# A change to a kernel

A Trainium2 kernel in raw Bass for eight cores. Each change is traced through the code before it is run; then its result is given, and at the end why.

## The inputs

From the reference program:

~~~python
D_MODEL = 1024
BATCH = 1
SEQ = 1024
DEPTH = 1
CHUNK = 64
D_MIX = D_MODEL
D_CONV = D_MIX // 2
CONV_WIDTH = 3
N_HEADS = 8
HEAD_DIM = (D_MIX - D_CONV) // N_HEADS
D_ATTN = N_HEADS * HEAD_DIM
ROT_DIM = HEAD_DIM // 4
ROPE_THETA = 500000.0
IDX_HEADS = 4
IDX_DIM = 64
IDX_ROT_DIM = IDX_DIM // 4
INDEX_TOPK = 256
Q_BLOCK = 128
EPS = 1e-6
SPLIT_SIZES = (
    D_CONV, D_CONV, D_CONV, D_CONV,
    D_ATTN, D_ATTN, D_ATTN, D_ATTN,
    IDX_HEADS * IDX_DIM, IDX_DIM, IDX_HEADS,
)
PROJ_DIM = sum(SPLIT_SIZES)
kernel_name = "hybrid_shortconv_dsa_sandwich"
_drawn_inputs = setup_inputs
def setup_inputs(seed: int = 0) -> dict:
    key = jax.random.key(seed)
    ks = jax.random.split(key, 7)
    x = jax.random.normal(ks[0], (BATCH, SEQ, D_MODEL), jnp.float32)
    norm_pre_g = 1.0 + 0.05 * jax.random.normal(ks[1], (DEPTH, D_MODEL), jnp.float32)
    w_in = jax.random.normal(ks[2], (DEPTH, D_MODEL, PROJ_DIM), jnp.float32) * (D_MODEL ** -0.5)
    conv_w = jax.random.normal(ks[3], (DEPTH, CONV_WIDTH, D_CONV), jnp.float32) * (CONV_WIDTH ** -0.5)
    w_out = jax.random.normal(ks[4], (DEPTH, D_MIX, D_MODEL), jnp.float32) * (D_MIX ** -0.5)
    norm_post_g = 1.0 + 0.05 * jax.random.normal(ks[5], (DEPTH, D_MODEL), jnp.float32)
    return {"x": x, "norm_pre_g": norm_pre_g, "w_in": w_in, "conv_w": conv_w,
            "w_out": w_out, "norm_post_g": norm_post_g}
def setup_inputs(seed=0):
    import zlib
    import numpy as np
    out = dict(_drawn_inputs(seed))
    spreads = {}
    factors = {}
    for name, (base, spread) in spreads.items():
        noise = np.random.default_rng([zlib.crc32(name.encode()), seed]).standard_normal(out[name].shape)
        drawn = base * np.exp(spread * noise) if base else spread * noise
        out[name] = __import__('jax').numpy.asarray(drawn.astype(out[name].dtype))
    for name, factor in factors.items():
        out[name] = (out[name] * factor).astype(out[name].dtype)
    return out
~~~

## The kernel

This version passes the check below. Parts that the changes do not touch are left out, as marked.

~~~python
from contextlib import ExitStack
import numpy as np
import concourse.bass as bass
from concourse import mybir
F32 = mybir.dt.float32
F32R = mybir.dt.float32r
BF16 = mybir.dt.bfloat16
I32 = mybir.dt.int32
I16 = mybir.dt.int16
U16 = mybir.dt.uint16
ALU = mybir.AluOpType
ACT = mybir.ActivationFunctionType
CORES = 8
P = 128
SEQ, DM = 1024, 1024
TILES = SEQ // P
KB = DM // P
HALF = 512
CHUNK = 64
TOPK = 256
HEADS, HD = 8, 64
IH = 4
ROT = 16
RH = ROT // 2
DC = 512
CB = DC // P
TAPS = 3
HALO = TAPS - 1
OWN = P + HALO
IQC = IH * HD + IH
PAIRS = HEADS // 2
BIG = 3.0e38
ADMIT, REFUSE = 3.4028235e38, -3.3895314e38
EPS = 1e-6
SCALE = HD ** -0.5
IDX_SCALE = (HD ** -0.5) * (IH ** -0.5)
BITS = 16
RANK0 = 2.0 * TOPK
WARM_UP = 8
K_UNITS = (0, 1, 6, 7)
Q_BLOCK, H_BLOCK, C_BLOCK, ZA_BLOCK, ZC_BLOCK, B_BLOCK = range(6)
BLOCK_COL = {"q": 4 * DC, "h": 0, "c": 2 * DC, "zc": 3 * DC, "b": DC, "za": 7 * DC}
Q_UNITS = tuple(range(2, 6))
V_UNITS = tuple(range(8, 12))
OWN_UNITS = {0: Q_UNITS, **{b: tuple(range(8 + 4 * b, 12 + 4 * b)) for b in range(1, 6)}}
OUT_UNITS = tuple(range(32, 40))
CONV_UNITS = OWN_UNITS[H_BLOCK] + OWN_UNITS[C_BLOCK]
RING = 5
FIRST_TAIL = V_UNITS[-1] + 2
TAIL_PLACES = (6, 3, 4, 0, 1, 2, 5)
FIRST = 2 * P
def steps(text):
    names = [(word.rstrip(".0123456789"), word) for word in text.split()]
    return [(name, *(int(n) for n in word[len(name):].split(".") if n)) for name, word in names]
SP_STEPS = steps("""w13 w14 w15 w16 w17 w18 w19 w20 w21 w22 w23 w24 w25 w26 w27 w28 w29 w30 w31 w32 w33 w34 w35 w36 w37 xr w38 w39""")
PE_STEPS = steps("""W1.0 W1.1 W1.2 W1.3 W2.0 W2.1 W2.2 W2.3 S0 W3.0 S1 W3.1 S2 T0 W3.2 W3.3 S3 T1 O0 W4.0 S4 W4.1 O1 W4.2 T2 W4.3 S5
T3 W5.0 W5.1 T4 O2 W5.2 O3 W5.3 S6 T5 Y S7 O4 T6 F0 O5 F1 T7 F2 O6 F3 O7 F4 F5 F6 F7""")
ACT_STEPS = steps("""v5 v6 v7 h20 h21 h22 h23 h24 h25 h26 e0 e1 h27 t0 e2 ta h28 t1 o0 h29 e3 h30 o1
h31 t2 h32 tc e4 t3 h33 h34 e5 o2 t4 h35 o3 h36 h37 t5 y e6 o4 h38 t6 e7 o5 t7 h39 o6 o7""")
DVE_STEPS = steps("""v5 v6 v7 hx u m0 m1 m2 p0 ga r0 r1 r2 m3 p1 o0 r3 cv o1 m4 p2 gz m5 p3 r4 r5 o2 p4 o3 gb m6 yq p5 y
r6 m7 o4 p6 o5 r7 p7 o6 o7""")
POOL_UNITS = tuple(range(20, 40))
TASKS = {2: ["Q"], 6: ["H11"], 13: ["R4", "R5"], 14: ["R6", "R7"], 16: ["V0", "B"], 18: ["V1"], 20: ["V2"], 23: ["V3"],
         25: ["K0"], 26: ["K1"], 27: ["V4"], 28: ["K2"], 29: ["K3"]}
V_BANK = (0, 1, 2, 3, 4, 5, 6, 7)
IDX_BANKS = (0, 1, 2)
CONV_BANK = {H_BLOCK: 0, C_BLOCK: 4}
LOGITS = [(h, n) for h in range(IH) for n in range(2)]
def build(nc, t_in, out):
    ctx = ExitStack()
    base = [(nc.sbuf_base + 63) // 64 * 64]
    size = {F32: 4, F32R: 4, BF16: 2, I32: 4}
    def place(name, shape, dt, at=None):
        n = (size[dt] * int(np.prod(shape[1:])) + 31) // 32 * 32
        off = base[0] if at is None else at
        if at is None:
            base[0] += n
        assert off + n <= nc.sbuf_usable_end, (name, off, n, nc.sbuf_usable_end)
        return nc.alloc_sbuf_tensor_at(name, shape, dt, offset=off), off, off + n
    def sem(name):
        return ctx.enter_context(nc.semaphore(name))
    with ctx:
        xh, X, _ = place("xh", [P, KB, SEQ], F32R)
        xl, o_xl, x_end = place("xl", [P, KB, SEQ], F32R)
        xraw, _, _ = place("xraw", [P, KB, SEQ], F32, o_xl)
        KH, o_KH, _ = place("KH", [P, PAIRS, SEQ], F32R)
        KL, o_KL, _ = place("KL", [P, PAIRS, SEQ], F32R)
        rotG, _, _ = place("rotG", [P, SEQ], F32, o_KH + (PAIRS - 1) * 4 * SEQ)
        rotX, _, _ = place("rotX", [P, SEQ], F32, o_KH + (PAIRS - 2) * 4 * SEQ)
        Kf, _, _ = place("Kf", [P, PAIRS, SEQ], F32, o_KL)
        sq, _, e = place("sq", [P, 2, SEQ], F32, o_KL)
        diag, _, _ = place("diag", [P, TILES, P], F32, o_KL)
        sqsum, _, e = place("sqsum", [P, SEQ], F32, e)
        xrow, _, e = place("xrow", [P, DM], F32, e)
        VP, o_V, _ = place("VP", [P, TILES, HEADS, 2, HD], F32R)
        wlo, o_wlo, _ = place("wlo", [P, RING, 2 * HALF], F32R)
        wraw, _, _ = place("wraw", [P, RING, 2 * HALF], F32, o_wlo)
        whi, _, _ = place("whi", [P, RING, 2 * HALF], F32R)
        ident, _, _ = place("ident", [P, P], F32)
        ones, _, _ = place("ones", [P, P], F32)
        rbc, o_rbc, _ = place("rbc", [P, SEQ], F32)
        bias, _, _ = place("bias", [P, SEQ], BF16, o_rbc)
        xo, o_xo, _ = place("xo", [P, 2, KB, P], F32R)
        xoh, xol = xo[:, 0, :, :], xo[:, 1, :, :]
        xg, _, _ = place("xg", [P, KB, OWN], F32)
        rotC, o_rot, _ = place("rotC", [P, SEQ], F32)
        rotS, _, _ = place("rotS", [P, SEQ], F32)
        QTh, _, _ = place("QTh", [P, PAIRS, P], F32R)
        QTl, _, _ = place("QTl", [P, PAIRS, P], F32R)
        key, o_key, _ = place("key", [P, SEQ], F32)
        kd, o_kd, _ = place("kd", [P, SEQ], F32)
        halo_row, _, _ = place("halo_row", [P, DM], F32, o_key)
        sqj, _, _ = place("sqj", [P, DM], F32, o_kd)
        x_first, _, _ = place("x_first", [P, SEQ], F32, o_kd)
        kt, _, _ = place("kt", [P, SEQ], I32, o_kd)
        adm2, _, _ = place("adm2", [P, SEQ], F32, o_kd)
# ... lines 117 to 120 left out
        def small(name, n):
            return place(name, [P, n], F32)[0]
        gp = small("gp", KB)
        taps, _, _ = place("taps", [P, CB, TAPS], F32)
# ... lines 125 to 128 left out
        half_rstd, half_rstd2, halo_rstd2 = small("half_rstd", 1), small("half_rstd2", 1), small("halo_rstd2", 1)
# ... lines 130 to 133 left out
        nmax, rsum, rinv = small("nmax", HEADS), small("rsum", HEADS), small("rinv", HEADS)
        sso, stdo, rstdo = small("sso", 4), small("stdo", 1), small("rstdo", 1)
        r1, r2 = small("r1", HEADS * RH), small("r2", HEADS * RH)
        wi2, _, e = place("wi2", [P, KB, P], F32R, o_V)
        kiraw, _, e = place("kiraw", [P, KB, HD], F32, e)
        iqh, o_iqh, e = place("iqh", [P, KB, IQC], F32R, e)
        iql, o_iql, e = place("iql", [P, KB, IQC], F32R, e)
        sq_third, _, _ = place("sq_third", [P, SEQ], F32, o_iqh)
        squares = (sq[:, 0, :], sq[:, 1, :], sq_third[:])
        iqraw, _, _ = place("iqraw", [P, KB, IQC], F32, o_iql)
        kk, o_kk, e = place("kk", [P, SEQ], F32, e)
        assert e <= o_V + (TILES - 1) * 2 * 4 * DC
        ks, _, _ = place("ks", [P, SEQ], F32, o_KL + (PAIRS - 1) * 4 * SEQ)
        kc, _, _ = place("kc", [P, SEQ], F32, o_kd)
        kiH, _, e = place("kiH", [P, SEQ], F32R, o_V)
        rl, _, e = place("rl", [P, 2, HALF], F32, e)
        adm, _, e = place("adm", [P, SEQ], F32, e)
        qiH, _, e = place("qiH", [P, IH, P], F32R, e)
        qiL, _, e = place("qiL", [P, IH, P], F32R, e)
        iq, _, e = place("iq", [P, (IH + 1) * HD], F32, e)
        last_v = o_V + (TILES - 1) * 2 * 4 * DC
        assert e <= o_kk
        qs, _, _ = place("qs", [P, DC], F32, last_v)
        mE, o_mE, o_mC = place("mE", [P, SEQ], F32, o_V + (TILES - 2) * 2 * 4 * DC)
        junk, _, _ = place("junk", [P, SEQ], BF16, o_mE)
        mC, _, _ = place("mC", [P, SEQ], F32, o_mC)
        Pr, o_Pr, e = place("Pr", [P, 2, SEQ], F32, X)
        PT, o_PT, e = place("PT", [P, 2, TILES, 2, P], F32R, e)
        hT, _, e = place("hT", [P, CB, OWN], F32, e)
        u, _, e = place("u", [P, CB, OWN], F32, e)
        cv, _, e = place("cv", [P, CB, P], F32, e)
        cv1, _, e = place("cv1", [P, CB, P], F32, e)
        cv2, _, e = place("cv2", [P, CB, P], F32, e)
        tz, _, e = place("tz", [P, DC], F32, e)
        gz, _, e = place("gz", [P, DC], F32, e)
        ga, _, e = place("ga", [P, DC], F32, e)
        yc, _, e = place("yc", [P, CB, P], F32, e)
        yf, _, e = place("yf", [P, PAIRS, P], F32, e)
        other, _, e = place("other", [P, 2, P], F32, e)
        yTh, _, e = place("yTh", [P, KB, P], F32R, e)
        yTl, _, e = place("yTl", [P, KB, P], F32R, e)
        assert e <= x_end
        oS, _, e = place("oS", [P, DM], F32, o_Pr)
        sqo, _, e = place("sqo", [P, DM], F32, e)
        xr, _, _ = place("xr", [P, DM], F32, o_xo)
        gP, _, _ = place("gP", [P, DM], F32, o_xo + 4 * DM)
        banks = ctx.enter_context(nc.psum_tensor("banks", [P, 8, HALF], F32))
        pb = [banks[:, b, :] for b in range(8)]
        names = """gp_loaded tables_loaded xo_loaded halo_loaded own_loaded adm_loaded adm2_loaded taps_loaded xr_loaded gP_loaded
            ki_swapped stored consts_ready ident_ready x_hi x_lo wi_hi wi_lo iqw_hi iqw_lo
            w_hi w_lo xg_ready xo_hi xo_lo squares own_squares sq_step first_hi first_lo std_ready rstd_ready own_rstd
            sums_psum diag_ready rbc_psum rbc_ready ki_psum ki_tmp ki_sum ki_raw ki_rope ki_hi ki_lo iq_psum iq_ready iq_rope qiT_psum qi_hi qi_lo
            logit_psum relu_ready key_step cand_ready below_ready search_step kd_ready sel_step bias_ready
            k_half k_psum k_raw k_gathered k_rope k_hi k_lo own_unit own_psum q_ready q_rope qT_psum qT_hi qT_lo v_psum v_unit v_hi v_lo
            r2_built r2_psum r2_ready h_ready u_ready conv_step tz_ready gated y_conv ga_ready s_psum s_masked p_ready t_psum
            t_hi t_lo p_inv ga_scaled o_psum o_other o_step o_summed y_attn gzT_psum yc_hi yc_lo ya_hi ya_lo out_unit out_psum out_sq out_step out_std out_scaled out_ready""".split()
        S = {n: sem(n) for n in names}
        x_loaded = [sem(f"x_loaded{k}") for k in range(KB)]
        x_first_loaded = [sem(f"x_first_loaded{n}") for n in range(2)]
        ki_w_loaded = [sem(f"ki_w_loaded{a}") for a in range(2)]
        iq_w_loaded = [sem(f"iq_w_loaded{a}") for a in range(2)]
        unit_loaded = [sem(f"unit_loaded{a}") for a in range(len(TAIL_PLACES))]
        k_back = [sem(f"k_back{a}") for a in range(PAIRS)]
        def v_parts(t):
            split = VP[:, t, :, :, :].rearrange("p (g r) s d -> p g (r s) d", r=2)
            return split[:, :, 0:4:3, :], split[:, :, 1:3, :]
        def v_psum(t):
            return pb[V_BANK[t]].rearrange("p (g s d) -> p g s d", s=2, d=HD)
        block = ctx.enter_context(nc.Block())
        def released(n):
            if n in K_UNITS:
                half, second = divmod(K_UNITS.index(n), 2)
                return (S["k_psum"], 4 * half + 4) if second else (S["k_half"], half + 1)
            if n in V_UNITS:
                return (S["v_unit"], n - V_UNITS[0] + 1) if n < V_UNITS[-1] else (S["v_psum"], TILES)
            if n in OUT_UNITS:
                return S["out_unit"], n - OUT_UNITS[0] + 1
            b, j = next((b, us.index(n)) for b, us in OWN_UNITS.items() if n in us)
            return (S["own_unit"], 3 * b + j + 1) if j < 3 else (S["own_psum"], b + 1)
        def place_of(n):
            return n % RING if n < FIRST_TAIL else TAIL_PLACES[(n - FIRST_TAIL) % len(TAIL_PLACES)]
        def unit_raw(n):
            a = place_of(n)
            return wraw[:, a, :] if a < RING else more_raw[a - RING][:]
        def unit_lo(n):
            a = place_of(n)
            return wlo[:, a, :] if a < RING else more_lo[a - RING][:]
        def unit_hi(n):
            a = place_of(n)
            return whi[:, a, :] if a < RING else more_hi[a - RING][:]
        def unit_is_hi(n):
            return S["w_hi"], sum(1 for m in range(n + 1) if m not in CONV_UNITS)
        def unit_is_split(n):
            return S["w_lo"], sum(1 for m in range(n + 1) if m not in CONV_UNITS)
        def unit_arrived(n):
            return unit_loaded[place_of(n)], 16 * sum(1 for m in range(n + 1) if place_of(m) == place_of(n))
        @block.sync
        def _(sp):
            def load_unit(n):
                if place_of(n) >= RING and n < FIRST_TAIL + len(TAIL_PLACES):
                    sp.wait_ge(*((S["bias_ready"], 1) if place_of(n) == RING else (S["k_rope"], 3)))
                elif n >= RING:
                    sp.wait_ge(*released(max(m for m in range(n) if place_of(m) == place_of(n))))
                sp.dma_start(unit_raw(n), t_in["units"][n]).then_inc(unit_loaded[place_of(n)], 16)
            def load_x(k):
                sp.dma_start(xraw[:, k, :], t_in["xT"][k]).then_inc(x_loaded[k], 16)
            with nc.allow_non_contiguous_dma(reason="small tables"):
                sp.dma_start(x_first[:, 0:HALF], t_in["xT"][0][:, 0:HALF]).then_inc(x_first_loaded[0], 16)
                sp.dma_start(gp[:], t_in["gains"]).then_inc(S["gp_loaded"], 16)
                sp.dma_start(kiraw[:, 0:4, :], t_in["w_ki"][:, 0:4, :]).then_inc(ki_w_loaded[0], 16)
                sp.dma_start(x_first[:, HALF:SEQ], t_in["xT"][0][:, HALF:SEQ]).then_inc(x_first_loaded[1], 16)
                load_unit(0)
                for k in (1, 2, 3):
                    load_x(k)
                sp.dma_start(kiraw[:, 4:8, :], t_in["w_ki"][:, 4:8, :]).then_inc(ki_w_loaded[1], 16)
                load_unit(1)
                for k in (4, 5, 6, 7):
                    load_x(k)
                sp.dma_start(xg[:], t_in["own_T"]).then_inc(S["xo_loaded"], 16)
                for a in range(2):
                    sp.dma_start(iqraw[:, 4 * a:4 * a + 4, :], t_in["w_iq"][:, 4 * a:4 * a + 4, :]).then_inc(iq_w_loaded[a], 16)
# ... lines 255 to 270 left out
                def gather_k(b):
                    sp.wait_ge(S["k_raw"], 2 * b + 2)
                    for r in range(2):
                        to, of = 2 * ROT * b + ROT * r, HD * r
                        sp.dma_start(rotG[to:to + ROT, :], Kf[of:of + ROT, b, :]).then_inc(S["k_gathered"], 16)
                        sp.dma_start(rotX[to:to + RH, :], Kf[of + RH:of + ROT, b, :]).then_inc(S["k_gathered"], 16)
                        sp.dma_start(rotX[to + RH:to + ROT, :], Kf[of:of + RH, b, :]).then_inc(S["k_gathered"], 16)
                def scatter_k(b):
                    sp.wait_ge(S["k_rope"], 3)
                    for r in range(2):
                        of, to = 2 * ROT * b + ROT * r, HD * r
                        sp.dma_start(Kf[to:to + ROT, b, :], rotG[of:of + ROT, :]).then_inc(k_back[b], 16)
# ... lines 283 to 305 left out
        def _(pool):
            g = nc.gpsimd
            g.memset(ident[:], 0.0).then_inc(S["ident_ready"], 1)
            g.memset(ones[:], 1.0)
            g.memset(ss[:], 1.0)
            g.memset(eps[:], EPS)
            g.memset(zero[:], 0.0).then_inc(S["consts_ready"], 1)
            pool.wait_ge(S["ident_ready"], 1)
            g.affine_select(out=ident[:], in_=ident[:], compare_op=ALU.not_equal, fill=1.0, base=0,
                            pattern=[[-1, P]], channel_multiplier=1).then_inc(S["ident_ready"], 1)
            def split_unit(n):
                pool.wait_ge(*unit_is_hi(n))
                g.tensor_tensor(unit_lo(n), unit_raw(n), unit_hi(n).bitcast(F32), ALU.subtract).then_inc(S["w_lo"], 1)
            pool.wait_ge(*unit_is_hi(0))
            g.tensor_tensor(wlo[:, 0, FIRST:], wraw[:, 0, FIRST:], whi[:, 0, FIRST:].bitcast(F32), ALU.subtract).then_inc(S["w_lo"], 1)
            split_unit(1)
            pool.wait_ge(S["xo_loaded"], 16)
            pool.wait_ge(S["gp_loaded"], 16)
            g.tensor_tensor(xg[:], xg[:], gp[:].unsqueeze(2).to_broadcast((P, KB, OWN)), ALU.mult).then_inc(S["xg_ready"], 1)
            pool.wait_ge(S["xo_hi"], 1)
            g.tensor_tensor(xol, xg[:, :, HALO:OWN], xoh.bitcast(F32), ALU.subtract).then_inc(S["xo_lo"], 1)
            def rotate_k():
                pool.wait_ge(S["tables_loaded"], 64)
                pool.wait_ge(S["k_gathered"], 16 * 6 * PAIRS)
                g.tensor_tensor(rotX[:], rotX[:], rotS[:], ALU.mult).then_inc(S["k_rope"], 1)
                g.tensor_tensor(rotG[:], rotG[:], rotC[:], ALU.mult).then_inc(S["k_rope"], 1)
                pool.wait_ge(S["k_rope"], 2)
                g.tensor_tensor(rotG[:], rotG[:], rotX[:], ALU.add).then_inc(S["k_rope"], 1)
            def rest_of_k(b):
                pool.wait_ge(S["k_hi"], b + 1)
                g.tensor_tensor(KL[:, b, :], Kf[:, b, :], KH[:, b, :].bitcast(F32), ALU.subtract).then_inc(S["k_lo"], 1)
            for n in range(2, 11):
                split_unit(n)
            split_unit(11)
            rotate_k()
            for b in range(PAIRS):
                rest_of_k(b)
            for n in POOL_UNITS:
                split_unit(n)
        @block.tensor
        def _(pe):
            mm = nc.tensor.matmul
            def three(acc, lh, ll, rh, rl_, first, last):
                mm(acc, lh, rh, start=first, stop=False)
                mm(acc, lh, rl_, start=False, stop=False)
                return mm(acc, ll, rh, start=False, stop=last)
            def k_job(cb, n, k, unit, kk_):
                wh = unit_hi(unit).rearrange("p (k c) -> p k c", k=4)[:, kk_, (cb % 2) * P:(cb % 2 + 1) * P]
                wl = unit_lo(unit).rearrange("p (k c) -> p k c", k=4)[:, kk_, (cb % 2) * P:(cb % 2 + 1) * P]
                cols = slice(n * HALF, (n + 1) * HALF)
                return three(pb[3 + 2 * (cb % 2) + n], wh, wl, xh[:, k, cols], xl[:, k, cols], k == 0, k == KB - 1)
# ... lines 357 to 397 left out
            def own_unit(b, j, bank):
                n = OWN_UNITS[b][j]
                pe.wait_ge(*unit_is_split(n))
                hi, lo = unit_hi(n), unit_lo(n)
                for kk_ in range(2):
                    k = 2 * j + kk_
                    cols = slice(kk_ * HALF, (kk_ + 1) * HALF)
                    i = three(pb[bank], xoh[:, k, :], xol[:, k, :], hi[:, cols], lo[:, cols], k == 0, k == KB - 1)
                i.then_inc(S["own_unit"] if j < 3 else S["own_psum"], 1)
            def conv_unit(b, j):
                n = OWN_UNITS[b][j]
                pe.wait_ge(*unit_arrived(n))
                for k in (2 * j, 2 * j + 1):
                    for cb in range(CB):
                        cols = slice((k % 2) * HALF + cb * P, (k % 2) * HALF + (cb + 1) * P)
                        i = mm(pb[CONV_BANK[b] + cb][:, 0:OWN], unit_raw(n)[:, cols], xg[:, k, :], start=(k == 0), stop=(k == KB - 1))
                i.then_inc(S["own_unit"] if j < 3 else S["own_psum"], 1)
# ... lines 415 to 480 left out
            for kind, *at in PE_STEPS:
# ... lines 482 to 498 left out
                if kind == "S":
# ... lines 500 to 508 left out
                    for n in range(2):
                        cols = slice(n * HALF, (n + 1) * HALF)
                        i = three(pb[b0 + n], QTh[r:r + HD, blk, :], QTl[r:r + HD, blk, :], KH[r:r + HD, blk, cols], KL[r:r + HD, blk, cols], True, True)
                    i.then_inc(S["s_psum"], 1)
                if kind == "T":
                    pe.wait_ge(S["p_ready"], a + 1)
                    if a == 0:
                        pe.wait_ge(S["h_ready"], 1)
                    for hf in range(2):
                        if a >= 1:
                            pe.wait_ge(S["t_lo"], a)
                        for jj in range(4):
                            j = 4 * hf + jj
                            i = nc.tensor.transpose(pb[2 + hf][:, jj * P:(jj + 1) * P], Pr[:, a % 2, j * P:(j + 1) * P], ident[:])
                        i.then_inc(S["t_psum"], 1)
                if kind == "O":
                    pe.wait_ge(S["t_lo"], a + 1)
                    if a % 2:
                        pe.wait_ge(S["o_summed"], a)
                    elif a:
                        pe.wait_ge(S["y_attn"], a // 2)
                    else:
                        pe.wait_ge(S["u_ready"], 1)
                        pe.wait_ge(S["v_lo"], TILES)
                    for j in range(TILES):
                        i = mm(pb[4][:, 0:2 * P], VP[:, j, a, :, :].rearrange("p s d -> p (s d)"),
                               PT[:, a % 2, j, :, :].rearrange("p s r -> p (s r)"), start=(j == 0), stop=(j == TILES - 1))
                    if a % 2:
                        pe.wait_ge(S["ga_scaled"], a + 1)
                        i = nc.tensor.transpose(pb[4][:, 2 * P:3 * P], ga[:, (a // 2) * P:(a // 2 + 1) * P], ident[:])
                    i.then_inc(S["o_psum"], 1)
                if kind == "Y":
                    pe.wait_ge(S["gated"], 3)
                    for b in range(CB):
                        i = nc.tensor.transpose(pb[7][:, b * P:(b + 1) * P], gz[:, b * P:(b + 1) * P], ident[:])
                    i.then_inc(S["gzT_psum"], 1)
                if kind == "F":
                    n = OUT_UNITS[a]
                    if a == 0:
                        pe.wait_ge(S["s_masked"], HEADS - 1)
                    pe.wait_ge(S["yc_lo"] if a < 4 else S["ya_lo"], 1 if a < 4 else a - 3)
                    pe.wait_ge(*unit_is_split(n))
                    for hf in range(2):
# ... lines 552 to 558 left out
        def _(act):
            A = nc.scalar.activation
            def round_unit(n):
                act.wait_ge(*unit_arrived(n))
                A(unit_hi(n), unit_raw(n), ACT.Copy).then_inc(S["w_hi"], 1)
            nc.scalar.preload_act_table(ACT.Sqrt)
            act.wait_ge(S["gp_loaded"], 16)
            def round_ki(a):
                act.wait_ge(ki_w_loaded[a], 16)
                A(wi2[:, 4 * a:4 * a + 4, 0:HD], kiraw[:, 4 * a:4 * a + 4, :], ACT.Copy).then_inc(S["wi_hi"], 1)
# ... lines 569 to 664 left out
            def count(step, src):
                act.wait_ge(S["cand_ready"], step + 1 + (step >= BITS))
                A(junk[:, HALF:SEQ], src, ACT.Sign, scale=-1.0, bias=cand[:], accum_out=below[:]).then_inc(S["below_ready"], 1)
# ... lines 668 to 682 left out
            for kind, *at in ACT_STEPS:
# ... lines 684 to 691 left out
                if kind == "tc":
                    act.wait_ge(S["own_psum"], ZC_BLOCK + 1)
                    act.wait_ge(S["gated"], 1)
                    A(tz[:], pb[7], ACT.Tanh, scale=half_rstd[:]).then_inc(S["tz_ready"], 1)
                if kind == "e":
                    act.wait_ge(S["s_masked"], a + 1)
                    A(Pr[:, a % 2, :], Pr[:, a % 2, :], ACT.Exp, bias=nmax[:, a:a + 1], scale=-1.0, accum_out=rsum[:, a:a + 1]).then_inc(S["p_ready"], 1)
                if kind == "t":
                    if a >= 2:
                        act.wait_ge(S["o_psum"], a - 1)
                    act.wait_ge(S["t_psum"], 2 * a + 2)
                    A(PT[:, a % 2, :, 0, :], banks[:, 2:4, :].rearrange("p b (j s) -> p (b j) s", s=P), ACT.Copy).then_inc(S["t_hi"], 1)
                if kind == "o":
                    r, o = HD * (a % 2), HD * (1 - a % 2)
                    act.wait_ge(S["o_psum"], a + 1)
                    if a >= 2:
                        act.wait_ge(S["o_summed"], a - 1)
                    A(other[r:r + HD, 0, :], pb[4][o:o + HD, 0:P], ACT.Copy).then_inc(S["o_other"], 1)
                if kind == "y":
                    act.wait_ge(S["y_conv"], 1)
                    A(yTh[:, 0:CB, :], yc[:], ACT.Copy).then_inc(S["yc_hi"], 1)
            nc.scalar.preload_act_table(ACT.Sqrt)
            act.wait_ge(S["t_lo"], HEADS)
            act.wait_ge(S["ya_lo"], PAIRS)
            for n in range(2):
                act.wait_ge(S["out_psum"], n + 1)
                A(sqo[:, n * HALF:(n + 1) * HALF], pb[n], ACT.Square, accum_out=sso[:, n:n + 1]).then_inc(S["out_sq"], 1)
            act.wait_ge(S["out_step"], 1)
            A(stdo[:], sso[:, 2:3], ACT.Sqrt, bias=eps[:], scale=1.0 / DM).then_inc(S["out_std"], 1)
            act.wait_ge(S["out_ready"], 2)
            nc.scalar.dma_start(out[:, HALF:DM], oS[:, HALF:DM]).then_inc(S["stored"], 16)
        @block.vector
        def _(dve):
            V = nc.vector
# ... lines 726 to 740 left out
            def rest_of_ki(a):
                dve.wait_ge(S["wi_hi"], a + 1)
                V.tensor_tensor(wi2[:, 4 * a:4 * a + 4, HD:P], kiraw[:, 4 * a:4 * a + 4, :], wi2[:, 4 * a:4 * a + 4, 0:HD].bitcast(F32), ALU.subtract).then_inc(S["wi_lo"], 1)
            def rest_of_x(k, raw, cols):
                return V.scalar_tensor_tensor(xl[:, k, cols], raw, gp[:, k:k + 1], xh[:, k, cols].bitcast(F32), ALU.mult, ALU.subtract)
# ... lines 746 to 791 left out
            def scale_k(j):
                b, n = divmod(j, 2)
                cols = slice(n * HALF, (n + 1) * HALF)
                dve.wait_ge(S["k_psum"], j + 1)
                if j == 0:
                    dve.wait_ge(S["rbc_psum"], 2)
                    dve.wait_ge(S["own_squares"], 2)
                V.tensor_tensor(Kf[:, b, cols], pb[3 + 2 * (b % 2) + n], rbc[:, cols], ALU.mult).then_inc(S["k_raw"], 1)
            def rest_of_v(t):
                hi, lo = v_parts(t)
                dve.wait_ge(S["v_hi"], t + 1)
                for s in range(2):
                    i = V.scalar_tensor_tensor(lo[:, :, s, :], v_psum(t)[:, :, s, :], rstd[:, t:t + 1], hi[:, :, s, :].bitcast(F32), ALU.mult, ALU.subtract)
                i.then_inc(S["v_lo"], 1)
# ... lines 806 to 825 left out
            V.tensor_scalar(r2_diag[:, HALO:OWN], ident[:], own, own, ALU.mult, ALU.mult).then_inc(S["r2_built"], 1)
            V.tensor_scalar(r2_diag[:, 0:HALO], ident[:, 0:HALO], halo_rstd2[:], None, ALU.mult).then_inc(S["r2_built"], 1)
# ... lines 828 to 830 left out
            KEY_STEP = S["key_step"]
# ... lines 832 to 847 left out
            def task(s):
                if s[0] == "R":
                    scale_k(int(s[1:]))
                if s[0] == "V":
                    rest_of_v(int(s[1:]))
                if s[0] == "Q":
                    dve.wait_ge(S["qT_hi"], 1)
                    V.tensor_tensor(QTl[:].rearrange("p b s -> p (b s)"), pb[7], QTh[:].bitcast(F32).rearrange("p b s -> p (b s)"), ALU.subtract).then_inc(S["qT_lo"], 1)
            SM = S["search_step"]
# ... lines 857 to 888 left out
            dve.wait_ge(*last)
            V.tensor_scalar(mE[:], key[:], cand[:], None, ALU.is_equal).then_inc(st, 1)
            dve.wait_ge(st, at + 1)
            V.tensor_tensor_scan(mC[:], mE[:], zero[:].to_broadcast((P, SEQ)), RANK0, ALU.add, ALU.add).then_inc(st, 1)
            dve.wait_ge(st, at + 2)
            dve.wait_ge(S["below_ready"], 2 * BITS + 1)
            V.tensor_scalar(need[:], mC[:, SEQ - 1:SEQ], below[:], 0.5, ALU.add, ALU.mult).then_inc(st, 1)
            dve.wait_ge(st, at + 3)
            V.scalar_tensor_tensor(mE[:], mC[:], need[:], mE[:], ALU.is_le, ALU.mult).then_inc(st, 1)
            dve.wait_ge(st, at + 4)
            V.scalar_tensor_tensor(mE[:], key[:], cand[:], mE[:], ALU.is_le, ALU.subtract).then_inc(st, 1)
            dve.wait_ge(st, at + 5)
            dve.wait_ge(S["adm2_loaded"], 16)
            V.scalar_tensor_tensor(bias[:], mE[:], -BIG, adm2[:], ALU.mult, ALU.min).then_inc(S["bias_ready"], 1)
            CS = S["conv_step"]
            for kind, *at in DVE_STEPS:
                a = at[0] if at else None
                if kind == "v":
                    rest_of_v(a)
                if kind == "hx":
                    dve.wait_ge(S["own_psum"], H_BLOCK + 1)
                    dve.wait_ge(S["r2_ready"], 1)
                    V.tensor_tensor(hT[:], banks[:, 0:CB, 0:OWN], r2b[:].unsqueeze(1).to_broadcast((P, CB, OWN)), ALU.mult).then_inc(S["h_ready"], 1)
                if kind == "u":
                    dve.wait_ge(S["own_psum"], C_BLOCK + 1)
                    dve.wait_ge(S["h_ready"], 1)
                    V.tensor_tensor(u[:], banks[:, CB:2 * CB, 0:OWN], hT[:], ALU.mult).then_inc(S["u_ready"], 1)
                if kind == "cv":
                    dve.wait_ge(S["taps_loaded"], 16)
                    dve.wait_ge(S["u_ready"], 1)
                    for tap, to in ((2, cv), (1, cv1), (0, cv2)):
                        V.tensor_tensor(to[:], u[:, :, tap:tap + P], taps[:, :, tap:tap + 1].to_broadcast((P, CB, P)), ALU.mult).then_inc(CS, 1)
                    dve.wait_ge(CS, 2)
                    V.tensor_tensor(cv[:], cv[:], cv1[:], ALU.add).then_inc(CS, 1)
                    dve.wait_ge(CS, 4)
                    V.tensor_tensor(cv[:], cv[:], cv2[:], ALU.add).then_inc(CS, 1)
                if kind == "ga":
                    dve.wait_ge(S["tz_ready"], 1)
                    V.scalar_tensor_tensor(ga[:], tz[:], 1.0, pb[7], ALU.add, ALU.mult).then_inc(S["gated"], 1)
                    dve.wait_ge(S["gated"], 1)
                    V.tensor_scalar(ga[:], ga[:], half_rstd[:], None, ALU.mult).then_inc(S["ga_ready"], 1)
                if kind == "gz":
                    dve.wait_ge(S["tz_ready"], 2)
                    V.scalar_tensor_tensor(gz[:], tz[:], 1.0, pb[7], ALU.add, ALU.mult).then_inc(S["gated"], 1)
                if kind == "gb":
                    dve.wait_ge(S["own_psum"], B_BLOCK + 1)
                    dve.wait_ge(S["gated"], 2)
                    V.scalar_tensor_tensor(gz[:], pb[7], half_rstd2[:], gz[:], ALU.mult, ALU.mult).then_inc(S["gated"], 1)
                if kind == "m":
                    b0 = 5 * (a % 2)
                    dve.wait_ge(S["s_psum"], a + 1)
                    if a == 0:
                        dve.wait_ge(S["bias_ready"], 1)
                    if a >= 2:
                        dve.wait_ge(S["t_psum"], 2 * (a - 1))
                    V.tensor_tensor_reduce(Pr[:, a % 2, :], banks[:, b0:b0 + 2, :].rearrange("p b s -> p (b s)"), bias[:],
                                           -SCALE, BIG, ALU.add, ALU.min, nmax[:, a:a + 1]).then_inc(S["s_masked"], 1)
                if kind == "r":
                    mine = slice(a * HD, (a + 1) * HD)
                    dve.wait_ge(S["p_ready"], a + 1)
                    V.reciprocal(rinv[:, a:a + 1], rsum[:, a:a + 1]).then_inc(S["p_inv"], 1)
                    dve.wait_ge(S["ga_ready"], 1)
                    dve.wait_ge(S["p_inv"], a + 1)
                    V.tensor_scalar(ga[:, mine], ga[:, mine], rinv[:, a:a + 1], None, ALU.mult).then_inc(S["ga_scaled"], 1)
                if kind == "p":
                    dve.wait_ge(S["t_hi"], a + 1)
                    V.tensor_tensor(PT[:, a % 2, :, 1, :], banks[:, 2:4, :].rearrange("p b (j s) -> p (b j) s", s=P),
                                    PT[:, a % 2, :, 0, :].bitcast(F32), ALU.subtract).then_inc(S["t_lo"], 1)
                if kind == "o":
                    rows = slice(HD * (a % 2), HD * (a % 2) + HD)
                    pair = a // 2
                    dve.wait_ge(S["o_other"], a + 1)
                    V.tensor_tensor(other[rows, 1, :], pb[4][rows, 0:P], other[rows, 0, :], ALU.add).then_inc(S["o_step"], 1)
                    dve.wait_ge(S["o_step"], a + 1)
                    V.tensor_tensor(yf[rows, pair, :], pb[4][rows, P:2 * P], other[rows, 1, :], ALU.add).then_inc(S["o_summed"], 1)
                    if a % 2:
                        dve.wait_ge(S["o_summed"], a + 1)
                        V.tensor_tensor(yf[:, pair, :], yf[:, pair, :], pb[4][:, 2 * P:3 * P], ALU.mult).then_inc(S["y_attn"], 1)
                        dve.wait_ge(S["y_attn"], pair + 1)
                        V.tensor_copy(yTh[:, 4 + pair, :], yf[:, pair, :]).then_inc(S["ya_hi"], 1)
                        dve.wait_ge(S["ya_hi"], pair + 1)
                        V.tensor_tensor(yTl[:, 4 + pair, :], yf[:, pair, :], yTh[:, 4 + pair, :].bitcast(F32), ALU.subtract).then_inc(S["ya_lo"], 1)
                if kind == "yq":
                    dve.wait_ge(S["gzT_psum"], 1)
                    dve.wait_ge(CS, 5)
                    V.tensor_tensor(yc[:].rearrange("p b s -> p (b s)"), pb[7], cv[:].rearrange("p b s -> p (b s)"), ALU.mult).then_inc(S["y_conv"], 1)
                if kind == "y":
                    dve.wait_ge(S["yc_hi"], 1)
                    V.tensor_tensor(yTl[:, 0:CB, :], yc[:], yTh[:, 0:CB, :].bitcast(F32), ALU.subtract).then_inc(S["yc_lo"], 1)
            dve.wait_ge(S["gP_loaded"], 16)
            dve.wait_ge(S["xr_loaded"], 16)
            for n in range(2):
                cols = slice(n * HALF, (n + 1) * HALF)
                dve.wait_ge(S["out_sq"], n + 1)
                if n == 1:
                    V.tensor_tensor(sso[:, 2:3], sso[:, 0:1], sso[:, 1:2], ALU.add).then_inc(S["out_step"], 1)
                V.tensor_tensor(oS[:, cols], pb[n], gP[:, cols], ALU.mult).then_inc(S["out_scaled"], 1)
            dve.wait_ge(S["out_std"], 1)
# ... lines 987 to 989 left out
            for n in range(2):
                cols = slice(n * HALF, (n + 1) * HALF)
                V.scalar_tensor_tensor(oS[:, cols], oS[:, cols], rstdo[:], xr[:, cols], ALU.mult, ALU.add).then_inc(S["out_ready"], 1)
def kernel(x, norm_pre_g, w_in, conv_w, w_out, norm_post_g):
    import concourse.bacc as bacc
# ... lines 995 to 1009 left out
    units = keys[0] + blocks[0] + keys[1] + [u for b in blocks[1:] for u in b]
# ... lines 1011 to 1032 left out
    aps = {n: nc.dram_tensor(n, a.shape, mybir.dt.from_np(a.dtype), kind="ExternalInput").ap() for n, a in maps[0].items()}
    out = nc.dram_tensor("out", (P, DM), F32, kind="ExternalOutput").ap()
# ... lines 1035 to 1038 left out
~~~

## The check

Each version is built for the chip and then run in the instruction-level simulator with its race detector on. The run must end, and the outputs must be finite and agree with the reference within bounds. A version can fail by a data race, a semaphore race, a deadlock, NaN or inf, wrong values, a read of memory that it has not written, or a refusal by the build. The simulator fills memory that was never written with NaN and refuses most reads of bytes that still belong to an earlier tile.

## Change 1, to the kernel above

~~~diff
--- before.py
+++ after.py
@@ -46,22 +46,25 @@
 OUT_UNITS = tuple(range(32, 40))
 CONV_UNITS = OWN_UNITS[H_BLOCK] + OWN_UNITS[C_BLOCK]
 RING = 5
-FIRST_TAIL = V_UNITS[-1] + 2
-TAIL_PLACES = (6, 3, 4, 0, 1, 2, 5)
+FIRST_TAIL = CONV_UNITS[-1] + 1
+CONV_PLACES = (2, 3, 4, 0)
+TAIL_PLACES = (6, 1, 5, 2, 3, 4, 0)
 FIRST = 2 * P
 def steps(text):
     names = [(word.rstrip(".0123456789"), word) for word in text.split()]
     return [(name, *(int(n) for n in word[len(name):].split(".") if n)) for name, word in names]
-SP_STEPS = steps("""w13 w14 w15 w16 w17 w18 w19 w20 w21 w22 w23 w24 w25 w26 w27 w28 w29 w30 w31 w32 w33 w34 w35 w36 w37 xr w38 w39""")
+SP_STEPS = steps("""w13 w20 w14 w15 w16 w17 w18 w19 w21 w22 w23 w24 w25 w26 w27 w28 w29 w30 w31 w32 w33 w34 w35 w36 w37 xr w38 w39""")
 PE_STEPS = steps("""W1.0 W1.1 W1.2 W1.3 W2.0 W2.1 W2.2 W2.3 S0 W3.0 S1 W3.1 S2 T0 W3.2 W3.3 S3 T1 O0 W4.0 S4 W4.1 O1 W4.2 T2 W4.3 S5
 T3 W5.0 W5.1 T4 O2 W5.2 O3 W5.3 S6 T5 Y S7 O4 T6 F0 O5 F1 T7 F2 O6 F3 O7 F4 F5 F6 F7""")
-ACT_STEPS = steps("""v5 v6 v7 h20 h21 h22 h23 h24 h25 h26 e0 e1 h27 t0 e2 ta h28 t1 o0 h29 e3 h30 o1
-h31 t2 h32 tc e4 t3 h33 h34 e5 o2 t4 h35 o3 h36 h37 t5 y e6 o4 h38 t6 e7 o5 t7 h39 o6 o7""")
-DVE_STEPS = steps("""v5 v6 v7 hx u m0 m1 m2 p0 ga r0 r1 r2 m3 p1 o0 r3 cv o1 m4 p2 gz m5 p3 r4 r5 o2 p4 o3 gb m6 yq p5 y
+ACT_STEPS = steps("""v5 v6 v7 h21 h22 h23 h24 h25 h26 e0 e1 h27 t0 e2 ta h28 t1 g0 o0 h29 e3 g1 h30 o1
+h31 t2 g2 h32 tc e4 t3 g3 h33 h34 e5 o2 t4 g4 h35 o3 h36 h37 t5 g5 e6 o4 h38 t6 g6 e7 o5 t7 g7 h39 o6 o7""")
+DVE_STEPS = steps("""v5 v6 v7 hx u m0 m1 m2 p0 ga r0 r1 m3 p1 o0 r2 r3 o1 m4 p2 gz m5 p3 r4 r5 o2 p4 o3 gb m6 p5 yq
 r6 m7 o4 p6 o5 r7 p7 o6 o7""")
 POOL_UNITS = tuple(range(20, 40))
+CONV_AFTER = 27
 TASKS = {2: ["Q"], 6: ["H11"], 13: ["R4", "R5"], 14: ["R6", "R7"], 16: ["V0", "B"], 18: ["V1"], 20: ["V2"], 23: ["V3"],
-         25: ["K0"], 26: ["K1"], 27: ["V4"], 28: ["K2"], 29: ["K3"]}
+         25: ["K0"], 26: ["K1"], 27: ["V4"], 28: ["K2"], 29: ["K3"],
+         30: ["H20"]}
 V_BANK = (0, 1, 2, 3, 4, 5, 6, 7)
 IDX_BANKS = (0, 1, 2)
 CONV_BANK = {H_BLOCK: 0, C_BLOCK: 4}
@@ -95,7 +98,8 @@
         VP, o_V, _ = place("VP", [P, TILES, HEADS, 2, HD], F32R)
         wlo, o_wlo, _ = place("wlo", [P, RING, 2 * HALF], F32R)
         wraw, _, _ = place("wraw", [P, RING, 2 * HALF], F32, o_wlo)
-        whi, _, _ = place("whi", [P, RING, 2 * HALF], F32R)
+        whi, o_whi, _ = place("whi", [P, RING, 2 * HALF], F32R)
+        whi_raw, _, _ = place("whi_raw", [P, RING, 2 * HALF], F32, o_whi)
         ident, _, _ = place("ident", [P, P], F32)
         ones, _, _ = place("ones", [P, P], F32)
         rbc, o_rbc, _ = place("rbc", [P, SEQ], F32)
@@ -167,7 +171,6 @@
         tz, _, e = place("tz", [P, DC], F32, e)
         gz, _, e = place("gz", [P, DC], F32, e)
         ga, _, e = place("ga", [P, DC], F32, e)
-        yc, _, e = place("yc", [P, CB, P], F32, e)
         yf, _, e = place("yf", [P, PAIRS, P], F32, e)
         other, _, e = place("other", [P, 2, P], F32, e)
         yTh, _, e = place("yTh", [P, KB, P], F32R, e)
@@ -185,7 +188,7 @@
             sums_psum diag_ready rbc_psum rbc_ready ki_psum ki_tmp ki_sum ki_raw ki_rope ki_hi ki_lo iq_psum iq_ready iq_rope qiT_psum qi_hi qi_lo
             logit_psum relu_ready key_step cand_ready below_ready search_step kd_ready sel_step bias_ready
             k_half k_psum k_raw k_gathered k_rope k_hi k_lo own_unit own_psum q_ready q_rope qT_psum qT_hi qT_lo v_psum v_unit v_hi v_lo
-            r2_built r2_psum r2_ready h_ready u_ready conv_step tz_ready gated y_conv ga_ready s_psum s_masked p_ready t_psum
+            r2_built r2_psum r2_ready h_ready u_ready conv_step tz_ready gated y_conv s_psum s_masked p_ready t_psum
             t_hi t_lo p_inv ga_scaled o_psum o_other o_step o_summed y_attn gzT_psum yc_hi yc_lo ya_hi ya_lo out_unit out_psum out_sq out_step out_std out_scaled out_ready""".split()
         S = {n: sem(n) for n in names}
         x_loaded = [sem(f"x_loaded{k}") for k in range(KB)]
@@ -193,6 +196,7 @@
         ki_w_loaded = [sem(f"ki_w_loaded{a}") for a in range(2)]
         iq_w_loaded = [sem(f"iq_w_loaded{a}") for a in range(2)]
         unit_loaded = [sem(f"unit_loaded{a}") for a in range(len(TAIL_PLACES))]
+        second_loaded = [sem(f"second_loaded{a}") for a in range(RING)]
         k_back = [sem(f"k_back{a}") for a in range(PAIRS)]
         def v_parts(t):
             split = VP[:, t, :, :, :].rearrange("p (g r) s d -> p g (r s) d", r=2)
@@ -211,9 +215,15 @@
             b, j = next((b, us.index(n)) for b, us in OWN_UNITS.items() if n in us)
             return (S["own_unit"], 3 * b + j + 1) if j < 3 else (S["own_psum"], b + 1)
         def place_of(n):
+            if n in CONV_UNITS:
+                return CONV_PLACES[CONV_UNITS.index(n) // 2]
             return n % RING if n < FIRST_TAIL else TAIL_PLACES[(n - FIRST_TAIL) % len(TAIL_PLACES)]
+        def in_hi_half(n):
+            return n in CONV_UNITS and CONV_UNITS.index(n) % 2 == 1
         def unit_raw(n):
             a = place_of(n)
+            if in_hi_half(n):
+                return whi_raw[:, a, :]
             return wraw[:, a, :] if a < RING else more_raw[a - RING][:]
         def unit_lo(n):
             a = place_of(n)
@@ -226,15 +236,18 @@
         def unit_is_split(n):
             return S["w_lo"], sum(1 for m in range(n + 1) if m not in CONV_UNITS)
         def unit_arrived(n):
-            return unit_loaded[place_of(n)], 16 * sum(1 for m in range(n + 1) if place_of(m) == place_of(n))
+            if in_hi_half(n):
+                return second_loaded[place_of(n)], 16
+            return unit_loaded[place_of(n)], 16 * sum(1 for m in range(n + 1) if place_of(m) == place_of(n) and not in_hi_half(m))
         @block.sync
         def _(sp):
             def load_unit(n):
                 if place_of(n) >= RING and n < FIRST_TAIL + len(TAIL_PLACES):
                     sp.wait_ge(*((S["bias_ready"], 1) if place_of(n) == RING else (S["k_rope"], 3)))
                 elif n >= RING:
-                    sp.wait_ge(*released(max(m for m in range(n) if place_of(m) == place_of(n))))
-                sp.dma_start(unit_raw(n), t_in["units"][n]).then_inc(unit_loaded[place_of(n)], 16)
+                    before = CONV_UNITS[0] if n in CONV_UNITS else n
+                    sp.wait_ge(*released(max(m for m in range(before) if place_of(m) == place_of(n))))
+                sp.dma_start(unit_raw(n), t_in["units"][n]).then_inc(unit_arrived(n)[0], 16)
             def load_x(k):
                 sp.dma_start(xraw[:, k, :], t_in["xT"][k]).then_inc(x_loaded[k], 16)
             with nc.allow_non_contiguous_dma(reason="small tables"):
@@ -340,8 +353,20 @@
             rotate_k()
             for b in range(PAIRS):
                 rest_of_k(b)
+            def convolve():
+                done = S["conv_step"]
+                pool.wait_ge(S["taps_loaded"], 16)
+                pool.wait_ge(S["u_ready"], 1)
+                for tap, to in ((2, cv), (1, cv1), (0, cv2)):
+                    g.tensor_tensor(to[:], u[:, :, tap:tap + P], taps[:, :, tap:tap + 1].to_broadcast((P, CB, P)), ALU.mult).then_inc(done, 1)
+                pool.wait_ge(done, 2)
+                g.tensor_tensor(cv[:], cv[:], cv1[:], ALU.add).then_inc(done, 1)
+                pool.wait_ge(done, 4)
+                g.tensor_tensor(cv[:], cv[:], cv2[:], ALU.add).then_inc(done, 1)
             for n in POOL_UNITS:
                 split_unit(n)
+                if n == CONV_AFTER:
+                    convolve()
         @block.tensor
         def _(pe):
             mm = nc.tensor.matmul
@@ -526,7 +551,7 @@
                     if a % 2:
                         pe.wait_ge(S["o_summed"], a)
                     elif a:
-                        pe.wait_ge(S["y_attn"], a // 2)
+                        pe.wait_ge(S["ya_lo"], a // 2)
                     else:
                         pe.wait_ge(S["u_ready"], 1)
                         pe.wait_ge(S["v_lo"], TILES)
@@ -707,9 +732,11 @@
                     if a >= 2:
                         act.wait_ge(S["o_summed"], a - 1)
                     A(other[r:r + HD, 0, :], pb[4][o:o + HD, 0:P], ACT.Copy).then_inc(S["o_other"], 1)
-                if kind == "y":
-                    act.wait_ge(S["y_conv"], 1)
-                    A(yTh[:, 0:CB, :], yc[:], ACT.Copy).then_inc(S["yc_hi"], 1)
+                if kind == "g":
+                    mine = slice(a * HD, (a + 1) * HD)
+                    act.wait_ge(S["gated"], 1)
+                    act.wait_ge(S["p_inv"], 2 * a + 2)
+                    A(ga[:, mine], ga[:, mine], ACT.Copy, scale=rinv[:, a:a + 1]).then_inc(S["ga_scaled"], 1)
             nc.scalar.preload_act_table(ACT.Sqrt)
             act.wait_ge(S["t_lo"], HEADS)
             act.wait_ge(S["ya_lo"], PAIRS)
@@ -900,7 +927,6 @@
             dve.wait_ge(st, at + 5)
             dve.wait_ge(S["adm2_loaded"], 16)
             V.scalar_tensor_tensor(bias[:], mE[:], -BIG, adm2[:], ALU.mult, ALU.min).then_inc(S["bias_ready"], 1)
-            CS = S["conv_step"]
             for kind, *at in DVE_STEPS:
                 a = at[0] if at else None
                 if kind == "v":
@@ -913,20 +939,9 @@
                     dve.wait_ge(S["own_psum"], C_BLOCK + 1)
                     dve.wait_ge(S["h_ready"], 1)
                     V.tensor_tensor(u[:], banks[:, CB:2 * CB, 0:OWN], hT[:], ALU.mult).then_inc(S["u_ready"], 1)
-                if kind == "cv":
-                    dve.wait_ge(S["taps_loaded"], 16)
-                    dve.wait_ge(S["u_ready"], 1)
-                    for tap, to in ((2, cv), (1, cv1), (0, cv2)):
-                        V.tensor_tensor(to[:], u[:, :, tap:tap + P], taps[:, :, tap:tap + 1].to_broadcast((P, CB, P)), ALU.mult).then_inc(CS, 1)
-                    dve.wait_ge(CS, 2)
-                    V.tensor_tensor(cv[:], cv[:], cv1[:], ALU.add).then_inc(CS, 1)
-                    dve.wait_ge(CS, 4)
-                    V.tensor_tensor(cv[:], cv[:], cv2[:], ALU.add).then_inc(CS, 1)
                 if kind == "ga":
                     dve.wait_ge(S["tz_ready"], 1)
                     V.scalar_tensor_tensor(ga[:], tz[:], 1.0, pb[7], ALU.add, ALU.mult).then_inc(S["gated"], 1)
-                    dve.wait_ge(S["gated"], 1)
-                    V.tensor_scalar(ga[:], ga[:], half_rstd[:], None, ALU.mult).then_inc(S["ga_ready"], 1)
                 if kind == "gz":
                     dve.wait_ge(S["tz_ready"], 2)
                     V.scalar_tensor_tensor(gz[:], tz[:], 1.0, pb[7], ALU.add, ALU.mult).then_inc(S["gated"], 1)
@@ -944,12 +959,10 @@
                     V.tensor_tensor_reduce(Pr[:, a % 2, :], banks[:, b0:b0 + 2, :].rearrange("p b s -> p (b s)"), bias[:],
                                            -SCALE, BIG, ALU.add, ALU.min, nmax[:, a:a + 1]).then_inc(S["s_masked"], 1)
                 if kind == "r":
-                    mine = slice(a * HD, (a + 1) * HD)
                     dve.wait_ge(S["p_ready"], a + 1)
                     V.reciprocal(rinv[:, a:a + 1], rsum[:, a:a + 1]).then_inc(S["p_inv"], 1)
-                    dve.wait_ge(S["ga_ready"], 1)
-                    dve.wait_ge(S["p_inv"], a + 1)
-                    V.tensor_scalar(ga[:, mine], ga[:, mine], rinv[:, a:a + 1], None, ALU.mult).then_inc(S["ga_scaled"], 1)
+                    dve.wait_ge(S["p_inv"], 2 * a + 1)
+                    V.tensor_scalar(rinv[:, a:a + 1], rinv[:, a:a + 1], half_rstd[:], None, ALU.mult).then_inc(S["p_inv"], 1)
                 if kind == "p":
                     dve.wait_ge(S["t_hi"], a + 1)
                     V.tensor_tensor(PT[:, a % 2, :, 1, :], banks[:, 2:4, :].rearrange("p b (j s) -> p (b j) s", s=P),
@@ -963,18 +976,20 @@
                     V.tensor_tensor(yf[rows, pair, :], pb[4][rows, P:2 * P], other[rows, 1, :], ALU.add).then_inc(S["o_summed"], 1)
                     if a % 2:
                         dve.wait_ge(S["o_summed"], a + 1)
-                        V.tensor_tensor(yf[:, pair, :], yf[:, pair, :], pb[4][:, 2 * P:3 * P], ALU.mult).then_inc(S["y_attn"], 1)
+                        V.tensor_tensor(yTh[:, 4 + pair, :], yf[:, pair, :], pb[4][:, 2 * P:3 * P], ALU.mult).then_inc(S["ya_hi"], 1)
+                        V.tensor_tensor(pb[4][:, 3 * P:4 * P], yf[:, pair, :], pb[4][:, 2 * P:3 * P], ALU.mult).then_inc(S["y_attn"], 1)
                         dve.wait_ge(S["y_attn"], pair + 1)
-                        V.tensor_copy(yTh[:, 4 + pair, :], yf[:, pair, :]).then_inc(S["ya_hi"], 1)
                         dve.wait_ge(S["ya_hi"], pair + 1)
-                        V.tensor_tensor(yTl[:, 4 + pair, :], yf[:, pair, :], yTh[:, 4 + pair, :].bitcast(F32), ALU.subtract).then_inc(S["ya_lo"], 1)
+                        V.tensor_tensor(yTl[:, 4 + pair, :], pb[4][:, 3 * P:4 * P], yTh[:, 4 + pair, :].bitcast(F32), ALU.subtract).then_inc(S["ya_lo"], 1)
                 if kind == "yq":
                     dve.wait_ge(S["gzT_psum"], 1)
-                    dve.wait_ge(CS, 5)
-                    V.tensor_tensor(yc[:].rearrange("p b s -> p (b s)"), pb[7], cv[:].rearrange("p b s -> p (b s)"), ALU.mult).then_inc(S["y_conv"], 1)
-                if kind == "y":
+                    dve.wait_ge(S["conv_step"], 5)
+                    flat_cv = cv[:].rearrange("p b s -> p (b s)")
+                    V.tensor_tensor(yTh[:, 0:CB, :].rearrange("p b s -> p (b s)"), pb[7], flat_cv, ALU.mult).then_inc(S["yc_hi"], 1)
+                    V.tensor_tensor(pb[7], pb[7], flat_cv, ALU.mult).then_inc(S["y_conv"], 1)
                     dve.wait_ge(S["yc_hi"], 1)
-                    V.tensor_tensor(yTl[:, 0:CB, :], yc[:], yTh[:, 0:CB, :].bitcast(F32), ALU.subtract).then_inc(S["yc_lo"], 1)
+                    dve.wait_ge(S["y_conv"], 1)
+                    V.tensor_tensor(yTl[:, 0:CB, :].rearrange("p b s -> p (b s)"), pb[7], yTh[:, 0:CB, :].bitcast(F32).rearrange("p b s -> p (b s)"), ALU.subtract).then_inc(S["yc_lo"], 1)
             dve.wait_ge(S["gP_loaded"], 16)
             dve.wait_ge(S["xr_loaded"], 16)
             for n in range(2):
~~~

### Trace

1. The hunks, in order.
 - Constants: FIRST_TAIL 13→20; new CONV_PLACES; TAIL_PLACES reordered; w20 moved ahead of w14; h20 moved from ACT_STEPS to TASKS[30]; g0..g7 added to ACT; cv and y removed from DVE_STEPS, with r2 and yq moved.
 - Memory: whi_raw aliases whi; yc is gone.
 - Semaphores: ga_ready gone, second_loaded[5] added.
 - place_of, unit_raw, unit_arrived, load_unit: a conv unit of odd index sits in whi.
 - Pool: convolve after split 27.
 - PE: O of even a waits ya_lo.
 - ACT: `y` becomes `g`.
 - DVE: cv and ga's second op leave; r scales rinv; o and yq put a full product in PSUM banks 4 and 7.

2. Places. Units 0..11 keep n%5. Conv units: 12,13→2; 14,15→3; 16,17→4; 18,19→0. Tail: 20→6, 21→1, 22→5, 23→2, 24→3, 25→4, 26→0, 27→6, then repeating, up to 39→4. No space is added: whi_raw has `at`, and yc only shrinks the X overlay.

3. Is whi free when a conv unit lands there? `before = CONV_UNITS[0]` makes units 12 and 13 wait for the release of 7, (k_psum, 8). 14,15 wait v_unit 1; 16,17 v_unit 2; 18,19 v_unit 3. k_psum is raised after the matmuls of `three`, which read hi and lo after w_lo, so the ACT write and Pool read of whi[2] precede it. TensorE's matmuls complete in program order. The V job is left out (v_step); its semaphore already released wlo, but where it is raised is not printed.

4. Who overwrites the pair later? Unit 23, place 2: the largest earlier m is 13, released by own_unit 3·1+1+1=5, after both 12 and 13. Unit 24: 15, own_psum 2. Unit 25: 17, own_unit 8. Unit 26: 19, own_psum 3. h23 writes whi[2] only after unit 23 arrived, hence after 13 was read. Later: 27 waits own_unit 10, 30 own_psum 4, 34 own_psum 5, 39 out_unit 1. All name the true previous holder.

5. Arrival counts. Unit 12: m=2,7,12 gives 48. Unit 13: second_loaded[2] 16. Unit 23: 2,7,12,23 gives 64, with 13 excluded by `not in_hi_half(m)`. Unit 18: 0,5,10,18 gives 64. Unit 20: unit_loaded[6] 16; 27: 32. Each load follows consumption of the previous one on that semaphore, so no early engine increments fill a count.

6. H20 in the search. Unit 20 takes place 6, and 20 < 27, so SP waits k_rope 3, the wait old w13 had there. ACT's w_hi order stays 11 then 20: count 13 as unit_is_hi(20) says. h20 now writes more_hi[1] before bias_ready. Is that live memory? more_* is placed in left-out lines; the wait for that place names k_rope 3, which ends the use of rotC and rotS by Pool. Can ACT block at step 30? K0..K3 at 25..29 come earlier, and scatter_k itself waits k_rope 3. w13 needs k_psum 8, already needed by R7 at 14. Nothing printed makes w20 depend on search steps 30 or 31. The rest of SP before its steps, and `task`, are left out; no guess.

7. ACT and SP against PE. h21 needs v_psum 8; h22 needs bias_ready, after all search tasks; h26 needs W2.3, before S0. h27 needs W3.0, which needs unit 20 split and u_ready 1. h29 needs W3.2 before O0; h33 needs W4.2, before T2, and t2 precedes h33. h37 needs W5.2, after O2, whose inputs are p2 and ya_lo 1. h39 needs F0, before T7. All advance.

8. g and r. p_inv rises twice per head: reciprocal to 2a+1, scale to 2a+2. DVE is FIFO and r runs in order 0..7. g0: p_inv 2; r0 follows ga, which needs `ta`, before t1 in ACT. g3: p_inv 8; r3 needs e3, which precedes g3, and m3, which precedes r3. g7: p_inv 16; r7 needs e7, before o5 and t7, and r7 stands before p7. O1 waits ga_scaled 2, given by g0 and g1 before ACT o1. O7 waits 8, given by g7 before o7. Value: (tz+1)·za·(rinv·half_rstd), as before up to rounding. gated 1 covers the ga write, and ACT owns the slices afterwards; PE reads them after ga_scaled. A [P,1] pointer scale is an ordinary ACTIVATE operand, and the Trainium skill's "ScalarE: Activation LUTs" has copy in every table set.

9. Convolution on Pool. Inputs: taps_loaded 16, u_ready 1, the same waits as before. Three multiplies, `done` 2 covers cv and cv1, 4 covers cv2 and the first add. A Q7 core works in order and each partition stays with its core, so the third multiply cannot complete before the second. The cv area overlays x; u_ready follows own_psum 3, which follows PE's x reads. All operands are SBUF. Could it block unit 28? u comes before m0, so no. DVE's yq waits conv_step 5.

10. o for odd a. Reads of pb[4][2P:3P] give yTh, then the product goes to pb[4][3P:4P], fp32, one PSUM input each. y_attn and ya_hi waits precede the subtract. Can PE enter bank 4 meanwhile? O2 waits ya_lo 1, O4 2, O6 3: the last DVE read of the pair. The old y_attn wait would not have covered this; the new one does. ACT's next o needs that O. Columns 3P:4P are not written by matmuls (0:2P) or the transpose (2P:3P).

11. yq. yTh=pb[7]·cv, then pb[7]·cv in place. Both waits precede the subtract. One PSUM input each, 4-byte output, as "PSUM — Partial Sum Buffer" in the Trainium skill requires. PE last wrote bank 7 in Y (gzT_psum 1); S7 uses 5,6, T 2,3. F's sums are read from pb[n], banks 0 and 1. yc_hi is now raised only here; F0..F3 wait yc_lo 1.

12. DVE order with PE: p5 before yq; Y follows T5, which needs p_ready 6 and t_lo 5 (p4), and gated 3 from gb. F0 needs yc_lo, done before O5. m7 needs T5 and S7. r6 needs e6, after g5 (p_inv 12, r5 done). No cycle. Removed ga_ready has no remaining printed use; conv_step is used by name.

13. Nothing printed fails. The riskiest new access is the DMA of conv units into whi, closed by `released(max(m for m in range(before) ...))`; next is the product in bank 4, closed by `pe.wait_ge(S["ya_lo"], a // 2)`. The residual risk is H20 against left-out SP code, a deadlock if that blocks on late search steps. The forecast is a pass.

Verdict before the run: it passes the check (chance of passing: 79 in 100).

### Result

The version passed the check. It also gave the right result on a Trainium2 chip.

## Why change 1 passed

A near version failed with a data race:

~~~text
PsumBankConflict: PSUM bank conflict (core 0): PE WRITE(banks) and the earlier DVE WRITE(banks) both use PSUM bank 4, partitions 0-31, and nothing orders them: the earlier instruction is DVE instruction #291 and engine PE is only synchronized with DVE instructions through #289.
Prior Instruction I-2420 : DVE TensorTensor out=[dt.float32@banks_set+2432:[[4096, 128], [1, 128]]] in=[dt.float32@yf_149_set+256:[[512, 128], [1, 128]], dt.float32@banks_set+2304:[[4096, 128], [1, 128]]] op=AluOpType.mult  update:S[y_attn]++1
[cut]
~~~

From that version to this one:

~~~diff
--- before.py
+++ after.py
@@ -549,6 +549,8 @@
                 if kind == "O":
                     pe.wait_ge(S["t_lo"], a + 1)
-                    if a:
+                    if a % 2:
                         pe.wait_ge(S["o_summed"], a)
+                    elif a:
+                        pe.wait_ge(S["ya_lo"], a // 2)
                     else:
                         pe.wait_ge(S["u_ready"], 1)
@@ -559,6 +561,4 @@
                     if a % 2:
                         pe.wait_ge(S["ga_scaled"], a + 1)
-                        if a > 1:
-                            pe.wait_ge(S["y_attn"], a // 2)
                         i = nc.tensor.transpose(pb[4][:, 2 * P:3 * P], ga[:, (a // 2) * P:(a // 2 + 1) * P], ident[:])
                     i.then_inc(S["o_psum"], 1)
~~~

The most exposed place is bank 4. DVE now writes a product into `pb[4][:, 3 * P:4 * P]` and reads it back for `yTl`, while PE's next head writes `pb[4][:, 0:2 * P]`. The PSUM page gives the rule: guard by bank and quadrant, so disjoint columns do not help. `pe.wait_ge(S["ya_lo"], a // 2)` at even `a` orders O2, O4 and O6 after the last DVE access of the previous pair.

The near version waited only for `o_summed` there and put the `y_attn` wait before the transpose of odd heads, after their matmuls. Its message names the `y_attn` product with input `yf` offset 256, which is pair 2, written in DVE step o5. PE was ordered only through #289. The code puts the `yTh` product between the `o_summed` write and #291, so #289 is the sixth `o_summed`, and the PE write is likely the first matmul of O6.

O2 and O4 escaped by other waits. `t_lo` 3 comes from p2, after o1; Y's `gated` 3 comes from gb, after o3. For O6, `t_lo` 7 comes from p6, before o5, so nothing else covered the product. The chip run shows the right result for this version; the near version on a chip is not run.

The trace in hindsight. Step 10 decided it: it asked whether PE can enter bank 4 while DVE finishes a pair, and closed it with `ya_lo` 1, 2 and 3 at O2, O4 and O6. The recount agrees on places, arrival counts, releases (`own_unit` 5, 8, 10; `own_psum` 2 to 5), `p_inv` 2a+2 and `ga_scaled`. Steps 3 and 6 rested partly on left-out lines: where `v_unit` is raised, where `more_hi` lies, and SP's code before its steps. The result settles step 13's doubt that H20 might deadlock.

To carry over. When a change makes one engine store an intermediate in spare columns of a PSUM bank that PE reuses, check that PE's next first write to that bank waits for the last access of the intermediate, for each loop trip separately, since unrelated waits can cover some trips and not others.
